# A change to a kernel

A Trainium2 kernel in raw Bass. Each change is traced through the code before it is run; then its result is given, and at the end why.

## The inputs

From the reference program:

~~~python
D_MODEL = 2048
BATCH = 1
SEQ = 128
DEPTH = 2
DEC_BATCH = 1
DEC_SEQ = 128
PAST_LEN = 128
GRID_W = 64
HEAD_DIM = 128
N_HEADS_A = D_MODEL // (2 * HEAD_DIM)
N_HEADS_B = D_MODEL // (2 * HEAD_DIM)
N_KV_B = max(1, N_HEADS_B // 4)
G_B = N_HEADS_B // N_KV_B
NA_ROWS = 8
NA_COLS = 16
WIN_B = 128
BLK = 128
D_RNN = D_MODEL
N_RG_BLOCKS = 16
RG_BLOCK = D_RNN // N_RG_BLOCKS
CONV_W = 4
CONV_PAD_L = 2
RG_C = 8.0
D_FF = 4 * D_MODEL
ROPE_BASE = 10000.0
EPS = 1e-6
NEG = -1e30
N_ATT_LAYERS = (DEPTH + 1) // 2
N_REC_LAYERS = DEPTH // 2
QA_W = N_HEADS_A * HEAD_DIM
QB_W = N_HEADS_B * HEAD_DIM
KVB_W = N_KV_B * HEAD_DIM
D_ATT_IN = 3 * QA_W + QB_W + 2 * KVB_W
D_ATT_OUT = QA_W + QB_W
kernel_name = "hybrid_diffusion_na_swa_rglru_step"
~~~

The reference program's inputs, by name, type and shape:

~~~text
x_prompt: float32 [1, 128, 2048]
x_sample: float32 [1, 128, 2048]
c: float32 [1, 2048]
cache_a_k: float32 [1, 1, 128, 8, 128]
cache_a_v: float32 [1, 1, 128, 8, 128]
cache_b_k: float32 [1, 1, 128, 2, 128]
cache_b_v: float32 [1, 1, 128, 2, 128]
state_rg_fwd: float32 [1, 1, 2048]
state_rg_bwd: float32 [1, 1, 2048]
c_ctx: float32 [2048]
w_ada: float32 [2, 2048, 12288]
b_ada: float32 [2, 12288]
g_pre_mix: float32 [2, 2048]
g_post_mix: float32 [2, 2048]
g_pre_ffn: float32 [2, 2048]
g_post_ffn: float32 [2, 2048]
w_att_in: float32 [1, 2048, 4608]
w_att_out: float32 [1, 2048, 2048]
sink_b: float32 [1, 2, 4]
rpb_a: float32 [1, 8, 15, 31]
w_rec_in: float32 [1, 2048, 4096]
conv_w: float32 [1, 4, 2048]
conv_b: float32 [1, 2048]
w_rg_a: float32 [1, 2, 16, 128, 128]
b_rg_a: float32 [1, 2, 2048]
w_rg_x: float32 [1, 2, 16, 128, 128]
b_rg_x: float32 [1, 2, 2048]
rg_lambda: float32 [1, 2, 2048]
w_rec_out: float32 [1, 2048, 2048]
w_ff1: float32 [2, 2048, 8192]
w_ff2: float32 [2, 8192, 2048]
~~~

## The kernel

This version passes the check below. Parts that the changes do not touch are left out, as marked.

~~~python
import concourse.bass as bass
from concourse import mybir
from contextlib import ExitStack
D = 2048
T = 128
NG = 2
P = 128
KC = D // P
FF = 4 * D
HD = 128
NA = 8
NKV = 2
QKV_W = 3 * NA * HD + NA * HD + 2 * NKV * HD
QA0, KA0, VA0, QB0, KB0, VB0 = 0, 1024, 2048, 3072, 4096, 4352
GRID_W = 64
RPB_ROWS, RPB_COLS = 15, 31
EPS = 1e-6
SCALE = float(HD) ** -0.5
BLK = 512
QKV_BLOCKS = QKV_W // BLK
TILE = 4
NRAW = 4
NSPLIT = 4
GELU_C = 0.7978845608028654
class Sweep:
    def __init__(self, name, n, mode, weight, col0, tiles, blocks, ada, ada_at, order, out, skew=True):
        self.name, self.n, self.mode = name, n, mode
        self.weight, self.col0 = weight, col0
        self.tiles, self.blocks = tiles, blocks
        self.ada, self.ada_at = ada, ada_at
        self.order = order
        self.out = out
        self.skew = skew
        self.halves = 2 * order.count("M")
        assert order.count("M") == tiles * blocks and len(order) % NRAW == 0
def plan(w):
    ma = "MA" * 4
    sweeps = [
        Sweep("ada0", 8, None, None, 0, 0, 0, "cols", (0, 0), "AAAA", None),
        Sweep("att_in_a", 4, "token", w["att_in"], 0, 4, 1, "gate", (0, 8), ma, "qkv"),
        Sweep("att_in_b", 5, "token", w["att_in"], 4, 4, 1, "cols", (0, 12), ma, "qkv"),
        Sweep("att_out_a", 3, "token", w["att_out"], 0, 4, 1, "cols", (0, 17), ma, "op"),
        Sweep("att_out_b", 1, "token", w["att_out"], 3, 4, 1, None, None, "MMMM", "op"),
        Sweep("ff1_0", 8, "feature", w["ff1_0"], 0, 4, 2, "cols", (1, 0), "MMA" * 4, "hidden"),
        Sweep("ff2_0", 4, "token", w["ff2_0"], 0, 16, 1, "gate", (0, 20), "MMA" * 4 + "M" * 8, "op", False),
        Sweep("rec_in_a", 4, "feature", w["rec_in"], 0, 4, 1, "gate", (1, 8), ma, "xr"),
        Sweep("rec_in_b", 4, "feature", w["rec_in"], 4, 4, 1, "cols", (1, 12), ma, "gr"),
        Sweep("rec_out", 4, "token", w["rec_out"], 0, 4, 1, "cols", (1, 16), ma, "op"),
        Sweep("ff1_1", 8, "feature", w["ff1_1"], 0, 4, 2, None, None, "M" * 8, "hidden"),
        Sweep("ff2_1", 4, "token", w["ff2_1"], 0, 16, 1, "gate", (1, 20), "MMA" * 4 + "M" * 8, "op", False),
    ]
    pos = half = ada = token = feature = gate = main = 0
    for s in sweeps:
        s.pos0, s.main0, s.half0, s.ada0, s.token0, s.feature0, s.gate0 = pos, main, half, ada, token, feature, gate
        pos += s.n * len(s.order)
        main += s.n * s.order.count("M")
        half += s.n * s.halves
        ada += s.n * bool(s.ada)
        gate += s.n * (s.ada == "gate")
        if s.mode == "token":
            token += s.n * s.blocks
        if s.mode == "feature":
            feature += s.n * s.blocks
    return sweeps
def hybrid_step(nc, A, out):
    fp32 = mybir.dt.float32
    fp32r = mybir.dt.float32r
    ALU = mybir.AluOpType
    ACT = mybir.ActivationFunctionType
    AX = mybir.AxisListType.X
    def tiles_of(w):
        return w.rearrange("(t c p) n -> t p c n", c=TILE, p=P)
    W = {
        "att_in": tiles_of(A["w_att_in"][0]), "att_out": tiles_of(A["w_att_out"][0]),
        "rec_in": tiles_of(A["w_rec_in"][0]), "rec_out": tiles_of(A["w_rec_out"][0]),
        "ff1_0": tiles_of(A["w_ff1"][0]), "ff1_1": tiles_of(A["w_ff1"][1]),
        "ff2_0": tiles_of(A["w_ff2"][0]), "ff2_1": tiles_of(A["w_ff2"][1]),
    }
    W_ada = [tiles_of(A["w_ada"][layer]) for layer in range(2)]
    S = {s.name: s for s in plan(W)}
    sweeps = list(S.values())
    for s in sweeps:
        s.early = {"att_in_a": 8, "att_out_a": 4, "ff1_0": 8, "rec_in_a": 8, "rec_out": 6, "ff1_1": 8}.get(s.name, 0)
    ctx = ExitStack()
    with ctx:
        def sb(name, shape, dt=fp32):
            return ctx.enter_context(nc.sbuf_tensor(name, shape, dt))
        def sem(name):
            return ctx.enter_context(nc.semaphore(name))
        raw = sb("raw", [P, NRAW, TILE, BLK])
        w_hi = sb("w_hi", [P, NSPLIT, 2, BLK], fp32r)
        w_lo = sb("w_lo", [P, NSPLIT, 2, BLK], fp32r)
        xt = sb("xt", [P, KC, 2 * NG * T], fp32r)
        x = sb("x", [P, NG, D])
        gate = sb("gate", [P, NG, D])
        R = sb("R", [P, 16384])
        cond = sb("cond", [P, KC, 32])
        ada_sum = sb("ada_sum", [P, BLK])
        ada_rows = sb("ada_rows", [P, BLK], fp32r)
        bias_rows = sb("bias_rows", [P, BLK])
        gain_rows = sb("gain_rows", [P, BLK])
        ada_cols = sb("ada_cols", [P, 2, KC, NG])
        ident = sb("ident", [P, P])
        flip = sb("flip", [P, P])
        sel = sb("sel", [P, 4])
        sel_r = sb("sel_r", [P, 2], fp32r)
        vec_a = sb("vec_a", [P, 96])
        vec_r = sb("vec_r", [P, 13 * KC])
        window = sb("window", [P, T])
        rope_cos = sb("rope_cos", [P, 64])
        rope_sin = sb("rope_sin", [P, 64])
        rpb = sb("rpb", [P, 4, T])
        th_a = rpb[:, :, :].rearrange("p (d h) t -> p d (h t)", d=2)
# ... lines 114 to 129 left out
        xc = R[:, 0:4096].rearrange("p (c g t) -> p c g t", g=NG, t=T)
        gr = R[:, 4096:8192].rearrange("p (c t) -> p c t", t=NG * T)
        w_rg = R[:, 8192:9216].rearrange("p (s k j) -> p s k j", s=2, k=4)
        xr = R[:, 9216:10240].rearrange("p (c g t) -> p c g t", c=4, g=NG)
# ... lines 134 to 156 left out
        ps = [ctx.enter_context(nc.psum_tensor(f"bank{i}", [P, BLK], fp32)) for i in range(8)]
        raw_landed = [sem(f"raw_landed{i}") for i in range(NRAW)]
        hi_ready = sem("hi_ready")
        lo_ready = sem("lo_ready")
# ... lines 161 to 192 left out
        lam_exp = sem("lam_exp")
        rg_ready = sem("rg_ready")
        x_ready = sem("x_ready")
        ssq_ready = sem("ssq_ready")
# ... lines 197 to 237 left out
        block = ctx.enter_context(nc.Block())
        def first(it):
            return isinstance(it, int) and it == 0
        RG_GATES_AT, RG_TANHS_AT, RG_DRIVE_AT, RG_SCAN_AT = (0, 2, 3, 5), (2, 3, 5, 7), (3, 4, 6, 7), (0, 1, 3, 5)
        NORM_BANKS = (6, 7, 5)
        PROB_BANKS = ((0, 1, 2), (0, 1, 2), (0, 1, 2), (5, 6, 7))
        NORM_BEFORE = ("att_in_a", "ff1_0", "rec_in_a", "ff1_1")
        NORM_ADA = {0: 8, 1: 20, 2: 28, 3: 44}
        def heads_of(i):
            if i < 2:
                return True, QA0 + i * BLK, KA0 + i * BLK, VA0 + i * BLK, 4 * i, 4
            return False, QB0 + (i - 2) * BLK, KB0 + (i - 2) * HD, VB0 + (i - 2) * HD, NA + i - 2, 1
        def stream(s, it, p):
            return p % NRAW, 16 * (s.pos0 // NRAW + it * (len(s.order) // NRAW) + p // NRAW + 1)
        def released(s, it, p):
# ... lines 253 to 265 left out
            return ada_used, TILE * b.ada0 + i * b.order.count("A") + b.order[:upto].count("A")
        def iterations(eng, s, body, before):
            body(s, 0, before)
            if s.n == 2:
                body(s, 1, (s, 0))
            elif s.n > 2:
                with eng.Fori(1, s.n) as it:
                    body(s, it, (s, it - 1))
            return s, s.n - 1
        class Steps:
            def __init__(self, eng, sem):
                self.eng, self.sem, self.n, self.ahead = eng, sem, 0, 0
            def __call__(self, ins):
                self.n += 1
                ins.then_inc(self.sem, 1)
                self.eng.wait_ge(self.sem, self.n + self.ahead)
        @block.sync
        def _(sp):
            def tiles(s, it, before):
                m = a = 0
                for p, kind in enumerate(s.order):
                    if kind == "M":
                        b, t = divmod(m, s.tiles)
                        w, col = s.weight[t], (s.col0 + it * s.blocks + b) * BLK
                        m += 1
                    else:
                        layer, col0 = s.ada_at
                        w, col = W_ada[layer][a], (col0 + it) * BLK
                        a += 1
                    if not isinstance(it, int):
                        col = sp.snap(col)
                    free = released(s, it, p)
                    if free:
                        sp.wait_ge(*free)
                    sp.dma_start(raw[:, p % NRAW, :, :], w[:, :, bass.ds(col, BLK)]).then_inc(raw_landed[p % NRAW], 16)
            sp.dma_start(stage[0:96, 0, :], A["vectors"][0:96, :]).then_inc(vec_a_landed, 16)
            sp.dma_start(ident[:, :], A["ident"]).then_inc(id_landed, 16)
# ... lines 303 to 306 left out
        def _(pool):
            def ada_loads(s, it, before):
                b = s.ada0 + it
                layer, col = s.ada_at
                if not isinstance(b, int) or b > 0:
                    pool.wait_ge(ada_row, b)
                src = A["b_ada"][layer:layer + 1, bass.ds((col + it) * BLK, BLK)]
                pool.dma_start(bias_rows[0:2 * NG, :], src.broadcast_to([2 * NG, BLK])).then_inc(bias_landed, 16)
                if s.ada == "gate":
                    name = "g_post_ffn" if col >= 20 else "g_post_mix"
                    pool.wait_ge(ada_fin, b)
                    src = A[name][layer:layer + 1, bass.ds(it * BLK, BLK)]
                    pool.dma_start(gain_rows[:, :], src.broadcast_to([P, BLK])).then_inc(gain_landed, 16)
            def rsqrt(n):
                pool.wait_ge(mean_ready, n)
                nc.gpsimd.tensor_tensor(rstd, mean, half_neg, ALU.pow).then_inc(rstd_ready, 1)
# ... lines 323 to 332 left out
            def load_rpb(quad):
                for r in range(2):
                    for rk in range(2):
                        at = 4 * quad * RPB_ROWS * RPB_COLS + (rk - r + 7) * RPB_COLS - 48
                        src = bass.AP(tensor=A["rpb_a"].tensor, offset=at,
                                      ap=[[1, GRID_W], [RPB_ROWS * RPB_COLS, 4], [1, GRID_W]])
                        pool.dma_start(rpb[GRID_W * r:GRID_W * (r + 1), :, GRID_W * rk:GRID_W * (rk + 1)], src)\
                            .then_inc(rpb_landed, 16)
# ... lines 341 to 359 left out
            pool.wait_ge(stored, 16 * 4)
            iterations(pool, S["ff1_0"], ada_loads, None)
            iterations(pool, S["ff2_0"], ada_loads, None)
            rsqrt(4)
            rsqrt(5)
            iterations(pool, S["rec_in_a"], ada_loads, None)
            def rg_loads(s, it, before):
                for j in range(4):
                    if not (first(it) and j < 2):
                        pool.wait_ge(gates_done, 4 * it + j - 1)
                    for k, name in enumerate(("w_rg_a", "w_rg_x")):
                        src = A[name][0, :, bass.ds(4 * it + j, 1), :, :].rearrange("d o k j -> k d (o j)")
                        pool.dma_start(w_rg[:, j % 2, 2 * k:2 * k + 2, :], src).then_inc(rg_landed[j % 2], 16)
                ada_loads(s, it, before)
            pool.wait_ge(xt_ready, 3 * KC // 2)
            iterations(pool, S["rec_in_b"], rg_loads, None)
            iterations(pool, S["rec_out"], ada_loads, None)
            rsqrt(6)
            rsqrt(7)
            pool.wait_ge(state_rows_ready, 1)
            pool.dma_start(out["new_rg_fwd"].rearrange("a b (n k) -> (a b n) k", k=P), state_rows[0:KC, :]).then_inc(stored, 16)
            pool.dma_start(out["new_rg_bwd"].rearrange("a b (n k) -> (a b n) k", k=P), state_rows[KC:2 * KC, :]).then_inc(stored, 16)
            iterations(pool, S["ff2_1"], ada_loads, None)
            rsqrt(8)
            for k in range(4):
                pool.wait_ge(x_ready, 12 + k + 1)
                g, c = divmod(k, 2)
                pool.dma_start(out["y_prompt" if g == 0 else "y_sample"][0][:, c * 1024:(c + 1) * 1024],
                               x[:, g, c * 1024:(c + 1) * 1024]).then_inc(stored, 16)
            pool.wait_ge(stored, 16 * 10)
        @block.tensor
        def _(pe):
            def ada_tile(s, it, p, a):
                slot, landed = stream(s, it, p)
                b = s.ada0 + it
                pe.wait_ge(raw_landed[slot], landed)
                if a == 0 and not (isinstance(b, int) and b == 0):
                    pe.wait_ge(ada_row, b)
                for j in range(TILE):
                    mm = nc.tensor.matmul(ps[4][32 * j:32 * j + 32, :], cond[:, TILE * a + j, :],
                                          raw[:, slot, j, :], start=(a == 0), stop=(a == TILE - 1))
                mm.then_inc(ada_used, 1)
            def ada_end(s, it):
                b = s.ada0 + it
                pe.wait_ge(ada_row, b + 1)
                if not (isinstance(b, int) and b == 0):
                    pe.wait_ge(ada_fin, b)
                if s.name == "rec_in_a" and isinstance(it, int) and it == s.n - 1:
                    pe.wait_ge(gates_read, 4)
                if s.ada == "cols":
                    for m in range(BLK // P):
                        mm = nc.tensor.matmul(ps[5][:, NG * m:NG * m + NG], ada_rows[:, m * P:(m + 1) * P],
                                              sel_r[:, :], start=True, stop=True)
                else:
                    for g in range(NG):
                        mm = nc.tensor.matmul(ps[5 + g][:, :], sel_r[:, g:g + 1].broadcast_to([P, P]),
                                              ada_rows[:, :], start=True, stop=True)
                mm.then_inc(ada_small, 1)
            def token_half(s, h, g, hh, begin, end):
                for k in range(2):
                    c = (2 * hh + k) % KC
                    hi = xt[:, c, g * T:(g + 1) * T]
                    lo = xt[:, c, (NG + g) * T:(NG + g + 1) * T]
                    o = ps[g][:, :]
                    nc.tensor.matmul(o, hi, w_hi[:, h, k, :], start=(begin and k == 0), stop=False)
                    nc.tensor.matmul(o, hi, w_lo[:, h, k, :], start=False, stop=False)
                    mm = nc.tensor.matmul(o, lo, w_hi[:, h, k, :], start=False, stop=(end and k == 1))
                return mm
            def feature_half(s, h, m, hh, begin, end):
                for k in range(2):
                    c = (2 * hh + k) % KC
                    nc.tensor.matmul(ps[m][:, :], w_hi[:, h, k, m * P:(m + 1) * P], xt[:, c, :],
                                     start=(begin and k == 0), stop=False)
                    mm = nc.tensor.matmul(ps[m][:, 0:NG * T], w_lo[:, h, k, m * P:(m + 1) * P],
                                          xt[:, c, 0:NG * T], start=False, stop=(end and k == 1))
                return mm
            def rg_gates(it, j):
                n = 4 * it + j
                pe.wait_ge(rg_landed[j % 2], 32 * (2 * it + j // 2 + 1))
                pe.wait_ge(conv_ready, n + 1)
                if not (first(it) and j == 0):
                    pe.wait_ge(gates_read, n)
                if not first(it) and j == 0:
                    pe.wait_ge(ada_fin, S["rec_in_b"].ada0)
                for k in range(4):
                    at = (k % 2) * NG * T
                    mm = nc.tensor.matmul(ps[6 + k // 2][:, at:at + NG * T], w_rg[:, j % 2, k, :],
                                          xc[:, bass.ds(n, 1), :, :].rearrange("p o g t -> p (o g) t"), start=True, stop=True)
                mm.then_inc(gates_done, 1)
            def body(s, it, before):
                lanes = NG if s.mode == "token" else BLK // P
                m = a = 0
                for p, kind in enumerate(s.order):
                    if kind == "A":
                        ada_tile(s, it, p, a)
                        a += 1
                        if s.mode is None and a == 1 and before and before[0].ada:
                            ada_end(*before)
                        continue
                    b, t = divmod(m, s.tiles)
                    blk = it * s.blocks + b
                    for q in range(2):
                        hh = 2 * t + q
                        h = 2 * m + q
                        n = s.half0 + it * s.halves + h
                        if first(it) and s.name == "att_out_a" and hh == 2:
                            att_values(3)
                        if first(it) and b == 0 and s.name in NORM_BEFORE and hh + 3 < KC // 2:
                            turn_normed(NORM_BEFORE.index(s.name), hh + 3, hh + 4)
                        if first(it) and b == 0 and s.xt_ready is not None:
                            s_, base, per = s.xt_ready
                            pe.wait_ge(s_, base + hh // per + 1)
                        if s.out == "gr" and hh in RG_GATES_AT:
                            rg_gates(it, RG_GATES_AT.index(hh))
                        pe.wait_ge(lo_ready, n + 1)
                        if t == s.tiles - 1:
                            continue
                        for lane in range(lanes):
                            if hh == 0:
                                bank_free(s, blk, lane)
                            if s.mode == "token":
                                mm = token_half(s, h % NSPLIT, lane, hh, hh == 0, False)
                            else:
                                mm = feature_half(s, h % NSPLIT, lane, hh, hh == 0, False)
                        mm.then_inc(half_used, 1)
                    if t == s.tiles - 1:
                        for lane in range(lanes):
                            for q in range(2):
                                hh, h = 2 * t + q, 2 * m + q
                                if s.mode == "token":
                                    mm = token_half(s, h % NSPLIT, lane, hh, False, q == 1)
                                else:
                                    mm = feature_half(s, h % NSPLIT, lane, hh, False, q == 1)
                                if lane == lanes - 1:
                                    mm.then_inc(half_used, 1)
                                elif q == 1:
                                    mm.then_inc(g0_done if s.mode == "token" else chunk_done, 1)
                    m += 1
                    if m == (3 if s.out == "gr" else 2) and before and before[0].ada and before[0].skew:
                        ada_end(*before)
                    if not s.skew and m == 11:
                        ada_end(s, it)
            def bank_free(s, blk, lane):
                if s.mode == "token":
                    n = NG * (s.token0 + blk) - NG + lane + 1
                    if s.out == "qkv":
                        if not (first(blk) and s.token0 == 0):
                            pe.wait_ge(out_read_act, n)
                    elif not (first(blk) and s.name == "att_out_a"):
                        pe.wait_ge(out_read_dve, n - NG * QKV_BLOCKS)
                    if first(blk) and lane == 0 and s.feature0:
                        pe.wait_ge(chunk_read, 4 * s.feature0)
                else:
                    if not (first(blk) and s.feature0 == 0):
                        pe.wait_ge(chunk_read, 4 * (s.feature0 + blk) - 4 + lane + 1)
                    if first(blk) and lane == 0:
                        pe.wait_ge(out_read_dve, NG * (s.token0 - QKV_BLOCKS))
            def turn_normed(n, j0, j1):
                pe.wait_ge(diag_ready, n + 1)
                for j in range(j0, j1):
                    if j == 2:
                        pe.wait_ge(ada_fin, NORM_ADA[n])
                    if j >= 3:
                        pe.wait_ge(mod_ready, n * KC // 2 + j - 2)
                    for c in range(2):
                        for g in range(NG):
                            at = (c * NG + g) * T
                            mm = nc.tensor.matmul(ps[NORM_BANKS[j % 3]][:, at:at + T], x[:, g, (2 * j + c) * P:(2 * j + c + 1) * P],
                                                  diag[:, g, :], start=True, stop=True)
                    mm.then_inc(turned, 1)
            def att_turn(i):
                near, q0, k0, _, h0, nk = heads_of(i)
                if i == 0:
                    pe.wait_ge(out_read_act, NG * QKV_BLOCKS)
                    pe.wait_ge(cache_landed, 16 * 4)
                    pe.wait_ge(const_landed, 16 * 5)
                if i >= 2:
                    pe.wait_ge(heads_ready, i - 1)
                    pe.wait_ge(roped, 3)
                if i in (1, 2):
                    pe.wait_ge(bias_used, i)
                for g in range(NG):
                    for j in range(4):
                        nc.tensor.transpose(ps[g][:, j * T:(j + 1) * T], qkv[:, g, q0 + j * HD:q0 + (j + 1) * HD], ident[:, :])
                for j in range(nk):
                    for g in range(NG):
                        o = ps[2 + g][:, j * T:(j + 1) * T]
                        nc.tensor.transpose(o, qkv[:, g, k0 + j * HD:k0 + (j + 1) * HD], ident[:, :])
                    mm = nc.tensor.transpose(ps[4][:, j * T:(j + 1) * T], ctx_k[:, h0 + j, :], ident[:, :])
                mm.then_inc(qk_turned, 1)
            def att_scores(i):
                near = heads_of(i)[0]
                pe.wait_ge(qk_copied_act, i + 1)
                pe.wait_ge(qk_copied_dve, i + 1)
                for j in range(4):
                    kj = j if near else 0
                    for bank, g, keys in ((5, 0, k_t[:, 0, kj, :]), (6, 1, k_t[:, 1, kj, :]), (7, 1, ck_t[:, kj, :])):
                        mm = nc.tensor.matmul(ps[bank][:, j * T:(j + 1) * T], q_t[:, g, j, :], keys, start=True, stop=True)
                if near:
                    pe.wait_ge(rpb_landed, 16 * 4 * (i + 1))
                    mm = nc.tensor.matmul(ps[4][:, :], flip[:, :], rpb[:, :, :], start=True, stop=True)
                mm.then_inc(scores_done, 1)
            def att_values(i):
                _, q0, _, v0, h0, nk = heads_of(i)
                own_p, own_s, context = (ps[b] for b in PROB_BANKS[i])
                pe.wait_ge(probs_ready, i + 1)
                for j in range(4):
                    nc.tensor.transpose(own_p[:, j * T:(j + 1) * T], prob_p[:, j, :], ident[:, :])
                    nc.tensor.transpose(own_s[:, j * T:(j + 1) * T], prob_s[:, j, 0:T], ident[:, :])
                    mm = nc.tensor.transpose(context[:, j * T:(j + 1) * T], prob_s[:, j, T:2 * T], ident[:, :])
                mm.then_inc(probs_turned, 1)
                pe.wait_ge(probs_copied_act, i + 1)
                pe.wait_ge(probs_copied_dve, i + 1)
                for j in range(nk):
                    n = 4 * T // nk
                    cols = slice(j * n, (j + 1) * n)
                    keys = slice(q0 + j * n, q0 + (j + 1) * n)
                    vj = slice(v0 + j * HD, v0 + (j + 1) * HD)
                    nc.tensor.matmul(ps[3][:, cols], qkv[:, 0, vj], qkv[:, 0, keys], start=True, stop=True)
                    nc.tensor.matmul(ps[2][:, cols], qkv[:, 1, vj], qkv[:, 1, keys], start=True, stop=False)
                    mm = nc.tensor.matmul(ps[2][:, cols], ctx_v[:, h0 + j, :],
                                          pc_t[:, j * (4 // nk):(j + 1) * (4 // nk), :], start=False, stop=True)
                mm.then_inc(pv_done, 1)
            for s in sweeps:
                s.xt_ready = None
            S["att_in_a"].xt_ready = (xt_ready, 0, 1)
            S["att_out_a"].xt_ready = (heads_ready, 0, 2)
            S["ff1_0"].xt_ready = (xt_ready, KC // 2, 1)
            S["rec_in_a"].xt_ready = (xt_ready, 2 * KC // 2, 1)
            S["rec_out"].xt_ready = (y_split, 0, 1)
            S["ff1_1"].xt_ready = (xt_ready, 3 * KC // 2, 1)
            pe.wait_ge(vec_a_landed, 16)
            pe.wait_ge(id_landed, 32)
            nc.tensor.transpose(ps[5][:, 0:96], stage[0:96, 0, :], ident[0:96, 0:96]).then_inc(vec_turned, 1)
            pe.wait_ge(vec_r_landed, 32)
            nc.tensor.transpose(ps[6][:, 0:112], stage[0:112, 1, :], ident[0:112, 0:112])
            nc.tensor.transpose(ps[6][:, 112:208], stage[0:96, 2, :], ident[0:96, 0:96]).then_inc(vec_turned, 1)
            pe.wait_ge(vec_ready, 2)
            pe.wait_ge(cond_ready, 1)
            pe.wait_ge(sel_ready, 1)
            last = iterations(pe, S["ada0"], body, None)
            ada_end(*last)
            turn_normed(0, 0, 3)
            last = iterations(pe, S["att_in_a"], body, None)
            last = iterations(pe, S["att_in_b"], body, last)
            ada_end(*last)
            att_turn(0)
            att_scores(0)
            for i in range(3):
                att_turn(i + 1)
                att_scores(i + 1)
                att_values(i)
            last = iterations(pe, S["att_out_a"], body, None)
            last = iterations(pe, S["att_out_b"], body, last)
            turn_normed(1, 0, 3)
            last = iterations(pe, S["ff1_0"], body, None)
            last = iterations(pe, S["ff2_0"], body, last)
            turn_normed(2, 0, 3)
            last = iterations(pe, S["rec_in_a"], body, None)
            last = iterations(pe, S["rec_in_b"], body, last)
            ada_end(*last)
            last = iterations(pe, S["rec_out"], body, None)
            pe.wait_ge(scanned, KC)
            nc.tensor.matmul(ps[6][0:2 * KC, 0:P], states, ident[:, :], start=True, stop=True).then_inc(states_turned, 1)
            ada_end(*last)
            pe.wait_ge(state_rows_ready, 1)
            turn_normed(3, 0, 3)
            last = iterations(pe, S["ff1_1"], body, None)
            last = iterations(pe, S["ff2_1"], body, last)
        @block.scalar
        def _(act):
            def split(s, it, h):
                n = s.half0 + it * s.halves + h
                t, q = divmod(h, 2)
                p = [i for i, k in enumerate(s.order) if k == "M"][t]
                slot, landed = stream(s, it, p)
                if s.tiles == 16:
                    if first(it):
                        act.wait_ge(hidden_ready, hidden0[s.name] + 2 * h + 2)
                if q == 0:
                    act.wait_ge(raw_landed[slot], landed)
                if not isinstance(n, int) or n >= NSPLIT:
                    act.wait_ge(half_used, n - NSPLIT + 1)
                if s.tiles == 16:
                    c = 2 * h % KC
                    nc.scalar.activation(xt[:, c:c + 2, 0:NG * T], hidden[:, 2 * h:2 * h + 2, :], ACT.Copy)
                nc.scalar.activation(w_hi[:, h % NSPLIT, :, :], raw[:, slot, 2 * q:2 * q + 2, :], ACT.Copy)\
                    .then_inc(hi_ready, 1)
            def split_early(name, h0, h1):
                for h in range(h0, h1):
                    split(S[name], 0, h)
            def out_ready(s, blk, g):
                if g == 0:
                    act.wait_ge(g0_done, s.token0 + blk + 1)
                else:
                    act.wait_ge(half_used, s.half0 + (blk + 1) * 2 * s.tiles)
            def token_out(s, blk, g):
                out_ready(s, blk, g)
                if s.out == "qkv":
                    nc.scalar.activation(qkv[:, g, bass.ds((s.col0 + blk) * BLK, BLK)], ps[g][:, :], ACT.Copy)\
                        .then_inc(out_read_act, 1)
                else:
                    act.wait_ge(out_read_act, NG * (s.token0 + blk) + g)
                    nc.scalar.activation(ps[7][:, :], ps[g][:, :], ACT.Square,
                                         accum_out=ssq[:, g, bass.ds(s.col0 + blk, 1)]).then_inc(out_read_act, 1)
            def feature_out(s, blk, m):
                if m < 3:
                    act.wait_ge(chunk_done, 3 * (s.feature0 + blk) + m + 1)
                else:
                    act.wait_ge(half_used, s.half0 + (blk + 1) * 2 * s.tiles)
                dst = hidden[:, bass.ds(4 * (s.col0 + blk) + m, 1), :]
                if s.out == "xr":
                    dst = gel[:, m:m + 1, :]
                    if m == 0 and not first(blk):
                        act.wait_ge(conv_ready, 4 * blk)
                nc.scalar.activation(dst, ps[m][:, NG * T:2 * NG * T].rearrange("p (o t) -> p o t", o=1), ACT.Copy)\
                    .then_inc(lo_copied, 1)
            def rg_tanhs(it, j):
                n = 4 * it + j
                steps.n, steps.ahead = 0, n * 2
                act.wait_ge(gates_done, n + 1)
                if not first(it):
                    act.wait_ge(scanned, n - 3)
                for d in range(2):
# ... lines 684 to 692 left out
            def rg_roots(it):
                act.wait_ge(gates_read, 4 * it + 4)
                flat = root.rearrange("p c d n -> p (c d n)")
                nc.scalar.activation(flat, flat, ACT.Sqrt).then_inc(roots_ready, 1)
            def gelu_squares(blk):
                act.wait_ge(chunk_read, 4 * (S["rec_in_b"].feature0 + blk) + 4)
                if first(blk):
                    act.wait_ge(conv_ready, KC)
                else:
                    act.wait_ge(y_ready, blk)
                nc.scalar.activation(gel, gr[:, bass.ds(4 * blk, 4), :], ACT.Square,
                                     scale=(0.044715 * GELU_C) ** 0.5).then_inc(gelu_square, 1)
            def gelu_tanhs(blk):
                act.wait_ge(gelu_arg, blk + 1)
                nc.scalar.activation(gel, gel, ACT.Tanh).then_inc(gelu_tanh, 1)
            def body(s, it, before):
                for b in range(s.blocks):
                    last = (s, it * s.blocks + b - 1) if b else (before and (before[0], before[1] * before[0].blocks + before[0].blocks - 1))
                    for hh in range(2 * s.tiles):
                        h = b * 2 * s.tiles + hh
                        if not (first(it) and h < s.early):
                            split(s, it, h)
                        if last and last[0].mode == "token" and hh == 1:
                            for g in range(NG):
                                token_out(*last, g)
                        if last and last[0].mode == "feature" and hh == 1:
                            for m in range(4):
                                feature_out(*last, m)
                        if s.out == "gr":
                            if last[0] is s and hh == 3:
                                gelu_squares(last[1])
# ... lines 724 to 729 left out
            def flush(last):
                s, it = last
                blk = it * s.blocks + s.blocks - 1
                if s.mode == "token":
                    for g in range(NG):
                        token_out(s, blk, g)
                else:
                    for m in range(4):
                        feature_out(s, blk, m)
            def squares_of_x(n):
                for k in range(4):
                    g, c = divmod(k, 2)
                    if n == 0:
                        act.wait_ge(x_landed, 32)
                    else:
                        act.wait_ge(x_ready, 4 * (n - 1) + k + 1)
                    nc.scalar.activation(junk[:, k, :], x[:, g, c * 1024:(c + 1) * 1024], ACT.Square,
                                         accum_out=ssq_x[:, g, c:c + 1]).then_inc(ssq_ready, 1)
            def norm(n, ahead, h0):
                for j in range(KC // 2):
                    if j >= h0:
                        split_early(ahead, j, j + 1)
                    act.wait_ge(mod_ready, n * KC // 2 + j + 1)
                    nc.scalar.activation(xt[:, 2 * j:2 * j + 2, 0:NG * T],
                                         h_mod[:, j % 2].rearrange("p c g t -> p c (g t)"), ACT.Copy).then_inc(mod_hi, 1)
            def att_copy_qk(i):
                n = heads_of(i)[5] * T
                act.wait_ge(qk_turned, i + 1)
                nc.scalar.activation(q_t[:, 0].rearrange("p h t -> p (h t)"), ps[0][:, :], ACT.Copy)
                nc.scalar.activation(k_t[:, 0].rearrange("p h t -> p (h t)")[:, 0:n], ps[2][:, 0:n], ACT.Copy)\
                    .then_inc(qk_copied_act, 1)
            def att_scale(i):
                act.wait_ge(scores_done, i + 1)
                nc.scalar.activation(prob_s[:, :, T:2 * T], ps[7][:, :].rearrange("p (h t) -> p h t", h=4), ACT.Copy, scale=SCALE)
                if i >= 2:
                    nc.scalar.activation(prob_s[:, :, 0:T], ps[6][:, :].rearrange("p (h t) -> p h t", h=4), ACT.Copy, scale=SCALE)
                nc.scalar.activation(prob_p.rearrange("p h t -> p (h t)"), ps[5][:, :], ACT.Copy, scale=SCALE).then_inc(scores_scaled, 1)
            def att_exp(i):
                act.wait_ge(max_ready, i + 1)
                if i >= 2:
                    nc.scalar.activation(sink_e, sink_e, ACT.Exp)
                for g, pr in ((0, prob_p), (1, prob_s)):
                    for j in range(4):
                        e = nc.scalar.activation(pr[:, j, :], pr[:, j, :], ACT.Exp, bias=mx[:, g, j:j + 1],
                                                 accum_out=den[:, g, j:j + 1])
                e.then_inc(exp_done, 1)
            def att_copy_probs(i):
                q0 = heads_of(i)[1]
                act.wait_ge(probs_turned, i + 1)
                nc.scalar.activation(qkv[:, 0, q0:q0 + BLK], ps[PROB_BANKS[i][0]][:, :], ACT.Copy).then_inc(probs_copied_act, 1)
            def att_heads(i):
                act.wait_ge(pv_done, i + 1)
                for g in range(NG):
                    e = nc.scalar.activation(xt[:, 4 * i:4 * i + 4, g * T:(g + 1) * T],
                                             ps[3 - g][:, :].rearrange("p (h t) -> p h t", h=4), ACT.Copy)
                e.then_inc(heads_hi, 1)
# ... lines 786 to 797 left out
            flush(last)
            att_copy_qk(0)
            split_early("att_out_a", 2, 4)
            att_scale(0)
            att_exp(0)
            att_copy_qk(1)
            for i in range(4):
                att_copy_probs(i)
                if i < 3:
                    att_scale(i + 1)
                att_heads(i)
                if i < 3:
                    att_exp(i + 1)
                if i < 2:
                    att_copy_qk(i + 2)
            last = iterations(act, S["att_out_a"], body, None)
            last = iterations(act, S["att_out_b"], body, last)
            split_early("ff1_0", 0, 2)
            flush(last)
            split_early("ff1_0", 2, 4)
            squares_of_x(1)
            norm(1, "ff1_0", 4)
            last = iterations(act, S["ff1_0"], body, None)
            last = iterations(act, S["ff2_0"], body, last)
            split_early("rec_in_a", 0, 2)
            flush(last)
            split_early("rec_in_a", 2, 4)
            squares_of_x(2)
            norm(2, "rec_in_a", 4)
            last = iterations(act, S["rec_in_a"], body, None)
            last = iterations(act, S["rec_in_b"], body, last)
            split_early("rec_out", 0, 2)
            flush(last)
            split_early("rec_out", 2, 4)
            gelu_squares(3)
            for pair in range(KC // 2):
                if pair == 6:
                    gelu_tanhs(3)
                    split_early("rec_out", 4, 6)
                act.wait_ge(y_ready, pair // 2 + 1)
                nc.scalar.activation(xt[:, 2 * pair:2 * pair + 2, 0:NG * T],
                                     xc[:, 2 * pair:2 * pair + 2].rearrange("p c g t -> p c (g t)"), ACT.Copy)\
                    .then_inc(y_hi, 1)
            last = iterations(act, S["rec_out"], body, None)
            split_early("ff1_1", 0, 2)
            flush(last)
            split_early("ff1_1", 2, 4)
            squares_of_x(3)
            norm(3, "ff1_1", 4)
            last = iterations(act, S["ff1_1"], body, None)
            last = iterations(act, S["ff2_1"], body, last)
            flush(last)
        @block.vector
        def _(dve):
            steps = Steps(dve, dve_step)
            V = nc.vector
            def split(s, it, h):
                n = s.half0 + it * s.halves + h
                t, q = divmod(h, 2)
                slot = [i for i, k in enumerate(s.order) if k == "M"][t] % NRAW
                dve.wait_ge(hi_ready, n + 1)
                if s.tiles == 16:
                    c = 2 * h % KC
                    V.tensor_tensor(xt[:, c:c + 2, NG * T:2 * NG * T], hidden[:, 2 * h:2 * h + 2, :],
                                    xt[:, c:c + 2, 0:NG * T].bitcast(fp32), ALU.subtract)
                V.tensor_tensor(w_lo[:, h % NSPLIT, :, :], raw[:, slot, 2 * q:2 * q + 2, :],
                                w_hi[:, h % NSPLIT, :, :].bitcast(fp32), ALU.subtract).then_inc(lo_ready, 1)
            def split_early(name, h0, h1):
                for h in range(h0, h1):
                    split(S[name], 0, h)
            def token_out(s, blk, g):
                if s.out == "op":
                    dve.wait_ge(out_read_act, NG * (s.token0 + blk) + g + 1)
                    dst = gate[:, g, bass.ds((s.col0 + blk) * BLK, BLK)]
                    V.tensor_tensor(dst, ps[g][:, :], dst, ALU.mult).then_inc(out_read_dve, 1)
            def feature_out(s, blk, m):
                n = 4 * (s.feature0 + blk) + m
                dve.wait_ge(lo_copied, n + 1)
                dst = hidden[:, bass.ds(4 * (s.col0 + blk) + m, 1), :].rearrange("p o t -> p (o t)")
                if s.out == "xr":
                    dst = gel[:, m, :]
                V.tensor_tensor(dst, ps[m][:, 0:NG * T], dst, ALU.add).then_inc(chunk_read, 1)
                if s.out == "hidden":
                    dve.wait_ge(chunk_read, n + 1)
                    V.scalar_tensor_tensor(out=dst, in0=dst, scalar=0.0, in1=dst, op0=ALU.max, op1=ALU.mult)\
                        .then_inc(hidden_ready, 1)
            def ada_rows_out(s, it):
                b = s.ada0 + it
                dve.wait_ge(ada_used, TILE * (b + 1))
                dve.wait_ge(bias_landed, 16 * (b + 1))
                if not (isinstance(b, int) and b == 0):
                    dve.wait_ge(ada_small, b)
                V.tensor_tensor(ada_sum[:, :], ps[4][:, :], bias_rows[:, :], ALU.add).then_inc(ada_step, 1)
# ... lines 891 to 895 left out
            def ada_store(s, it):
                b = s.ada0 + it
                dve.wait_ge(ada_small, b + 1)
                if s.ada == "cols":
                    base = s.ada_at[1] - (12 if s.ada_at[1] >= 12 else 0)
                    flat = ada_cols[:, :, :, :].rearrange("p a c g -> p (a c g)")
                    V.tensor_copy(flat[:, bass.ds((base + it) * 4 * NG, 4 * NG)], ps[5][:, 0:4 * NG]).then_inc(ada_fin, 1)
                else:
                    dve.wait_ge(gain_landed, 16 * (s.gate0 + it + 1))
                    for g in range(NG):
                        e = V.tensor_tensor(gate[:, g, bass.ds(it * BLK, BLK)], ps[5 + g][:, :], gain_rows[:, :], ALU.mult)
                    e.then_inc(ada_fin, 1)
            def body(s, it, before):
                if s.mode is None:
                    if before:
                        ada_store(*before)
                    ada_rows_out(s, it)
                    return
                for b in range(s.blocks):
                    last = (s, it * s.blocks + b - 1) if b else (before and (before[0], before[1] * before[0].blocks + before[0].blocks - 1))
                    for hh in range(2 * s.tiles):
                        h = b * 2 * s.tiles + hh
                        if not (first(it) and h < s.early):
                            split(s, it, h)
                        if last and last[0].mode == "token" and hh == 1:
# ... lines 921 to 927 left out
                        if last and last[0].out == "xr" and hh == 3:
                            convolve(last[1])
                        if s.out == "gr":
                            if last[0] is s and hh in RG_SCAN_AT:
                                rg_scan(last[1], RG_SCAN_AT.index(hh))
# ... lines 933 to 936 left out
                            if last[0] is s and hh == 6:
                                outputs(last[1])
                        if before and before[0].ada and before[0].skew and b == 0:
                            if hh == 1:
                                ada_rows_out(*before)
                            if hh == 7:
                                ada_store(*before)
                        if not s.skew and hh == 19:
                            ada_rows_out(s, it)
                        if not s.skew and hh == 25:
                            ada_store(s, it)
            def gate_of(s, blk):
                return {"att_out_a": 12, "att_out_b": 12, "ff2_0": S["ff2_0"].ada0 + blk + 1,
                        "rec_out": S["rec_in_a"].ada0 + 4, "ff2_1": S["ff2_1"].ada0 + blk + 1}[s.name]
            def flush(last):
                s, it = last
                blk = it * s.blocks + s.blocks - 1
                if s.mode == "token":
                    if s.out == "op":
                        dve.wait_ge(ada_fin, gate_of(s, blk))
                    for g in range(NG):
                        token_out(s, blk, g)
                else:
                    for m in range(4):
                        feature_out(s, blk, m)
            def mean_of(sums, b):
                steps(V.tensor_reduce(mean, sums, AX, ALU.add))
                V.tensor_scalar(mean, mean, 1.0 / D, EPS, ALU.mult, ALU.add).then_inc(mean_ready, 1)
            def residual(n, ahead=None):
                dve.wait_ge(out_read_dve, NG * (blocks_done[n] - QKV_BLOCKS))
                mean_of(ssq, 4)
                if ahead:
                    split_early(ahead, 2, 3)
                dve.wait_ge(rstd_ready, 2 * n)
                for k in range(4):
                    g, c = divmod(k, 2)
                    cols = slice(c * 1024, (c + 1) * 1024)
                    V.scalar_tensor_tensor(out=x[:, g, cols], in0=gate[:, g, cols], scalar=rstd[:, g:g + 1],
                                           in1=x[:, g, cols], op0=ALU.mult, op1=ALU.add).then_inc(x_ready, 1)
            def norm_scale(n, ahead, h):
                dve.wait_ge(ssq_ready, 4 * (n + 1))
                mean_of(ssq_x, 2)
                split_early(ahead, h, h + 1)
                dve.wait_ge(rstd_ready, 2 * n + 1)
                for g in range(NG):
                    e = V.tensor_scalar(diag[:, g, :], ident[:, :], rstd[:, g:g + 1], None, ALU.mult)
                e.then_inc(diag_ready, 1)
            def norm(n, gain, ahead, h0):
                dve.wait_ge(ada_fin, NORM_ADA[n])
                steps(V.scalar_tensor_tensor(out=gs, in0=ada_cols[:, 1], scalar=1.0,
                                             in1=vec_a[:, gain:gain + KC].unsqueeze(2).broadcast_to([P, KC, NG]),
                                             op0=ALU.add, op1=ALU.mult))
                def rest(j):
                    dve.wait_ge(mod_hi, n * KC // 2 + j + 1)
                    V.tensor_tensor(xt[:, 2 * j:2 * j + 2, NG * T:2 * NG * T],
                                    h_mod[:, j % 2].rearrange("p c g t -> p c (g t)"),
                                    xt[:, 2 * j:2 * j + 2, 0:NG * T].bitcast(fp32), ALU.subtract).then_inc(xt_ready, 1)
                for j in range(KC // 2):
                    dve.wait_ge(turned, n * KC // 2 + j + 1)
                    if j >= 2:
                        dve.wait_ge(xt_ready, n * KC // 2 + j - 1)
                    for c in range(2):
                        for g in range(NG):
                            at = (c * NG + g) * T
                            e = V.tensor_scalar(h_mod[:, j % 2, c, g, :], ps[NORM_BANKS[j % 3]][:, at:at + T],
                                                gs[:, 2 * j + c, g:g + 1], ada_cols[:, 0, 2 * j + c, g:g + 1],
                                                ALU.mult, ALU.add)
                    e.then_inc(mod_ready, 1)
                    if j:
                        rest(j - 1)
                    if j >= h0:
                        split_early(ahead, j, j + 1)
                rest(KC // 2 - 1)
# ... lines 1010 to 1023 left out
            def att_copy_qk(i):
                n = heads_of(i)[5] * T
                dve.wait_ge(qk_turned, i + 1)
                V.tensor_copy(q_t[:, 1].rearrange("p h t -> p (h t)"), ps[1][:, :])
                V.tensor_copy(k_t[:, 1].rearrange("p h t -> p (h t)")[:, 0:n], ps[3][:, 0:n])
                V.tensor_copy(ck_t.rearrange("p h t -> p (h t)")[:, 0:n], ps[4][:, 0:n]).then_inc(qk_copied_dve, 1)
# ... lines 1030 to 1046 left out
            def att_norm(i):
                dve.wait_ge(exp_done, i + 1)
                if i >= 2:
                    steps(V.tensor_tensor(den, den, sink_e, ALU.add))
                steps(V.reciprocal(den, den))
                V.tensor_tensor(prob_p, prob_p, den[:, 0, :].unsqueeze(2).broadcast_to([P, 4, T]), ALU.mult)
                V.tensor_tensor(prob_s, prob_s, den[:, 1, :].unsqueeze(2).broadcast_to([P, 4, 2 * T]), ALU.mult)\
                    .then_inc(probs_ready, 1)
            def att_copy_probs(i):
                q0 = heads_of(i)[1]
                dve.wait_ge(probs_turned, i + 1)
                V.tensor_copy(qkv[:, 1, q0:q0 + BLK], ps[PROB_BANKS[i][1]][:, :])
                V.tensor_copy(pc_t.rearrange("p h t -> p (h t)"), ps[PROB_BANKS[i][2]][:, :]).then_inc(probs_copied_dve, 1)
            def att_heads(i):
                dve.wait_ge(heads_hi, i + 1)
                for g in range(NG):
                    e = V.tensor_tensor(xt[:, 4 * i:4 * i + 4, (NG + g) * T:(NG + g + 1) * T],
                                        ps[3 - g][:, :].rearrange("p (h t) -> p h t", h=4),
                                        xt[:, 4 * i:4 * i + 4, g * T:(g + 1) * T].bitcast(fp32), ALU.subtract)
                e.then_inc(heads_ready, 1)
            def decay_rates():
                lam = vec_r[:, LAM:LAM + 2 * KC]
                L = [lam_t[:, a, :] for a in range(6)]
# ... lines 1070 to 1084 left out
                V.tensor_scalar(vec_r[:, H0:H0 + 2 * KC], vec_r[:, H0:H0 + 2 * KC], 2.0, None, ALU.mult)
                V.tensor_scalar(lam, L[5], 2.0, None, ALU.mult).then_inc(rg_ready, 1)
            def convolve(blk):
                def param(base, m):
                    return vec_r[:, bass.ds(base + 4 * blk + m, 1)]
                def wait_taps(k):
                    dve.wait_ge(conv_step, 3 * blk + k)
                dve.wait_ge(chunk_read, 4 * (S["rec_in_a"].feature0 + blk) + 4)
                xs = [xr[:, m] for m in range(4)]
                ys = [xc[:, bass.ds(4 * blk + m, 1)].rearrange("p o g t -> p (o g) t") for m in range(4)]
# ... lines 1095 to 1110 left out
            def rg_drive(it, j):
                n = 4 * it + j
                drive_steps.n, drive_steps.ahead = 0, 2 * n
                dve.wait_ge(gates_read, n + 1)
                x_c = xc[:, bass.ds(n, 1)].rearrange("p o g t -> p o (g t)").broadcast_to([P, 2, NG * T])
                v = drive[:, j]
                drive_steps(V.scalar_tensor_tensor(out=v, in0=v, scalar=1.0, in1=x_c, op0=ALU.add, op1=ALU.mult))
                drive_steps(V.scalar_tensor_tensor(out=v, in0=decay[:, j], scalar=1.0, in1=v, op0=ALU.add, op1=ALU.mult))
# ... lines 1119 to 1135 left out
            def gelu_arguments(blk):
                dve.wait_ge(gelu_square, blk + 1)
                V.scalar_tensor_tensor(out=gel, in0=gel, scalar=GELU_C, in1=gr[:, bass.ds(4 * blk, 4), :],
                                       op0=ALU.add, op1=ALU.mult).then_inc(gelu_arg, 1)
            def outputs(blk):
                dve.wait_ge(gelu_tanh, blk + 1)
                V.scalar_tensor_tensor(out=gel, in0=gel, scalar=1.0, in1=gr[:, bass.ds(4 * blk, 4), :],
                                       op0=ALU.add, op1=ALU.mult).then_inc(gelu_ready, 1)
                dve.wait_ge(gelu_ready, blk + 1)
                dve.wait_ge(scanned, 4 * blk + 4)
                y = xc[:, bass.ds(4 * blk, 4)].rearrange("p c g t -> p c (g t)")
                V.scalar_tensor_tensor(out=y, in0=gel, scalar=0.25, in1=y, op0=ALU.mult, op1=ALU.mult)\
                    .then_inc(y_ready, 1)
# ... lines 1149 to 1242 left out
_OUTS = [("y_prompt", (1, T, D)), ("y_sample", (1, T, D)),
# ... lines 1244 to 1246 left out
_WHOLE = ["x_prompt", "x_sample", "cache_a_k", "cache_a_v", "cache_b_k", "cache_b_v", "w_ada", "b_ada",
# ... lines 1248 to 1266 left out
def kernel(**inputs):
# ... lines 1268 to 1277 left out
    arrays, A, out = {}, {}, {}
    for name, a in host.items():
        arrays[f"in_{name}"] = a
        A[name] = nc.dram_tensor(f"in_{name}", a.shape, mybir.dt.from_np(a.dtype), kind="ExternalInput").ap()
    for name, shape in _OUTS:
        out[name] = nc.dram_tensor(f"out_{name}", shape, mybir.dt.float32, kind="ExternalOutput").ap()
# ... lines 1284 to 1287 left out
~~~

## The check

Each version is built for the chip and then run in the instruction-level simulator with its race detector on. The run must end, and the outputs must be finite and agree with the reference within bounds. A version can fail by a data race, a semaphore race, a deadlock, NaN or inf, wrong values, a read of memory that it has not written, or a refusal by the build. The simulator fills memory that was never written with NaN and refuses most reads of bytes that still belong to an earlier tile. The race detector takes semaphore waits and drains, with what follows from them, as order. Queue order serves between TensorE's matmuls and transposes, except in the row-tile case below; on another engine it does not order a compute instruction's write after an earlier compute instruction's read, whatever the distance. It also counts as data races, when nothing orders them, two engines on one PSUM bank and 32-partition quadrant, reads included; two matmuls from different row tiles of one tiling mode into one bank and quadrant; and two Pool instructions in which different Q7 cores both read or both write the same 16 partitions, the cores being counted from each operand's start partition. A wait on an engine's compute instruction covers its earlier compute instructions. Most reads of SBUF or PSUM bytes last written under another tensor's name are refused, padding included.

## Change 1, to the kernel above

~~~diff
--- before.py
+++ after.py
@@ -495,7 +495,7 @@
                                 elif q == 1:
                                     mm.then_inc(g0_done if s.mode == "token" else chunk_done, 1)
                     m += 1
-                    if m == (3 if s.out == "gr" else 2) and before and before[0].ada and before[0].skew:
+                    if m == (2 if s.out == "gr" else 2) and before and before[0].ada and before[0].skew:
                         ada_end(*before)
                     if not s.skew and m == 11:
                         ada_end(s, it)
~~~

### Trace

1. The diff has one hunk, in the TensorE `body`. For `s.out == "gr"` the threshold at which `ada_end(*before)` is issued goes from `m == 3` to `m == 2`. Other sweeps already used 2. Touched: the position of the `ada_end` waits (`ada_row`, `ada_fin`, `gates_read`), its matmuls into `ps[5]` or `ps[5]`/`ps[6]`, and the increment of `ada_small`, all relative to `rg_gates` (banks 6 and 7, `gates_done`) and `half_used`. No buffer, shape or operand changes.

2. Which sweep is affected. Only `rec_in_b` has out "gr": n=4, tiles=4, blocks=1, order "MA"*4, half-steps hh 0..7. `RG_GATES_AT` is (0, 2, 3, 5). With M index t, hh is 2t and 2t+1. m becomes 1 after hh 0,1; 2 after hh 2,3; 3 after hh 4,5.
   Queue before the change: gates j=0 at hh 0, j=1 at hh 2, j=2 at hh 3, j=3 at hh 5, then `ada_end`.
   Queue now: gates j=0, 1, 2, then `ada_end` after hh 3, then later hh 4 and gates j=3 at hh 5.

3. First trip, it=0. `iterations(pe, S["rec_in_a"], body, None)` returns `s, s.n - 1`, which is (rec_in_a, 3), and that is passed as `before`. It has ada "gate" and the default skew True, so the condition holds at m=2. In `ada_end(rec_in_a, 3)`: `pe.wait_ge(ada_row, b + 1)` with b = ada0+3, `pe.wait_ge(ada_fin, b)`, then `if s.name == "rec_in_a" and isinstance(it, int) and it == s.n - 1: pe.wait_ge(gates_read, 4)`. Here it is the Python int 3 and s.n is 4, so the last wait is emitted.

4. Are the first two waits satisfiable at the new place? `ada_row` for that block comes from the Vector `ada_rows_out(*before)` at hh==1 of rec_in_b. It needs `ada_used` of rec_in_a's A tiles, already issued on TensorE, and the bias load. The Vector queue reaches hh 1 after splits whose inputs TensorE has already released. The internals of `ada_rows_out` are partly left out, but its printed waits do not depend on the moved code. `ada_fin` at b concerns the earlier block, stored during rec_in_a's last body. Both appear reachable.

5. Can `gates_read` reach 4 there? Consumers fix its unit. `rg_gates(it, j)` does `pe.wait_ge(gates_read, n)` with n = 4*it+j, `rg_drive` waits `gates_read, n + 1`, and `rg_roots` waits `gates_read, 4 * it + 4`. So each chunk n contributes one count, the fourth being chunk 3. The increment itself sits in the left-out part of `rg_tanhs`, but the printed opening of that routine is `act.wait_ge(gates_done, n + 1)`. For n=3 that is `gates_done` ≥ 4.

6. Who raises `gates_done`? The printed TensorE line is `mm.then_inc(gates_done, 1)` at the end of each `rg_gates`. By hh 3 the calls j=0, 1, 2 have been issued, so the value stops at 3. The fourth increment belongs to `rg_gates(0, 3)` at hh 5, behind `ada_end` in the same TensorE program. An engine cannot pass its own wait to reach it.

7. Could the count be met otherwise, for example by a different chunk counting twice? If each chunk gave two counts, `rg_gates` j=1 waiting for 1 could pass with chunk 0 half read, and the gate matmuls would overwrite banks still in use. The thresholds n, n+1 and 4*it+4 all agree on one per chunk. ScalarE's tanh calls for chunks 0, 1, 2 give 3, and the call for chunk 3 waits on `gates_done` 4. The cycle is: TensorE at `gates_read` ≥ 4, ScalarE at `gates_done` ≥ 4, and the producer of the latter behind the former.

8. Middle and last trips, it=1..3. `before` is (rec_in_b, it-1), whose name is not rec_in_a, so no `gates_read` wait is emitted. Ada is "cols", which writes only `ps[5][:, 0:8]`, away from gate banks 6 and 7 and from feature banks 0 to 3. The trailing `ada_end(*last)` is unchanged. These trips would have no bank quarrel from the move, but they are never reached.

9. Would a race surface before the stall? Ahead of the new wait the TensorE instructions are those of the passing version in the same order. The moved writes to `ps[5]` and `ps[6]` stand behind the wait that cannot be met, so they never execute and cannot collide with ScalarE's reads of bank 6.

10. Forecast: the unsatisfied wait on `gates_read` 4 in rec_in_b's first body occurs on every schedule, with TensorE and ScalarE waiting on each other and the remaining engines stalling behind them. A deadlock is expected, with no earlier fault found.

Verdict before the run: it deadlocks (chance of passing: 2 in 100).

### Result

The version deadlocked.

~~~text
DeadlockException: Deadlock detected!
simulate(): machine quiescent with 52 timeline(s) still parked — deadlock:
  core 0 I-12306: parked on SemWait { wait: SyncWait { sync_type: semaphore, id: 169, ant_name: Some("gates_read"), wait_mode: sem_ge_imm, wait_value: Some(4), wait_reg: None }, receive_overhead_ns: 7 }
  core 0 I-13869: parked on SemWait { wait: SyncWait { sync_type: semaphore, id: 168, ant_name: Some("gates_done"), wait_mode: sem_ge_reg, wait_value: None, wait_reg: Some("Pool_tmp_1726") }, receive_overhead_ns: 8 }
  core 0 I-5493: parked on SemWait { wait: SyncWait { sync_type: semaphore, id: 169, ant_name: Some("gates_read"), wait_mode: sem_ge_imm, wait_value: Some(4), wait_reg: None }, receive_overhead_ns: 29 }
[cut]
~~~

## Trying a fix

Steps 5 to 7 found this fault. I-12306 and I-5493 park on `gates_read` at 4, and I-13869 on `gates_done` at a register value; the rest is cut. Repair: count three reads, and order `ada_store` before chunk 3 reuses `ps[6]`.

~~~diff
--- before.py
+++ after.py
@@ -406,5 +406,5 @@
                     pe.wait_ge(ada_fin, b)
                 if s.name == "rec_in_a" and isinstance(it, int) and it == s.n - 1:
-                    pe.wait_ge(gates_read, 4)
+                    pe.wait_ge(gates_read, 3)
                 if s.ada == "cols":
                     for m in range(BLK // P):
@@ -440,5 +440,5 @@
                 if not (first(it) and j == 0):
                     pe.wait_ge(gates_read, n)
-                if not first(it) and j == 0:
+                if first(it) and j == 3:
                     pe.wait_ge(ada_fin, S["rec_in_b"].ada0)
                 for k in range(4):
@@ -940,5 +940,5 @@
                             if hh == 1:
                                 ada_rows_out(*before)
-                            if hh == 7:
+                            if hh == (5 if s.out == "gr" else 7):
                                 ada_store(*before)
                         if not s.skew and hh == 19:
~~~

Three chunks are issued before `ada_end`, so 3 is reachable and frees bank 6. Chunk 3 then waits for `ada_fin`, which protects Vector's read of that bank. Leaving `ada_store` at hh 7 would likely put it behind `rg_drive(0, 3)` and close a new cycle; hh 5 needs only `ada_end` and earlier splits. Left-out body lines are the remaining risk, chiefly another wait at hh 5, but the printed placements favour a pass. Chance of passing: 88 in 100.

The patched version passed the check.

The pass confirms that the cycle is gone with `ada_end` still at `m == 2`; the patch was not run on a chip. It cures the fault. Chunk 3's gates now wait for `ada_store`, an overlap given up for the bank. "needs only `ada_end` and earlier splits" is false: `ada_store` also waits on `gain_landed`. Placing `rg_drive(0, 3)` at hh 7 guessed at left-out lines, and no run tested the hh 5 hunk alone.

## Why change 1 failed

The deciding rule comes from the code: an increment cannot arrive when it depends on an instruction behind the unmet wait in the same engine's program. Before the change, `m == 3` put `ada_end` after hh 5, behind chunk 3's gates, and the next gates into `ps[6]`, those of chunk 4, waited on `ada_fin`. A chip would hang too (not run). The Trainium skill's page "Debugging Trainium Hangs" names unsatisfiable semaphore waits as a cause of hangs.

The trace in hindsight. The forecast of change 1 was right. Steps 3 and 6 decided it, and both hold. Step 5 rests on a left-out increment in `rg_tanhs`, inferred from its consumers' thresholds; the waits parked on `gates_read` at 4 agree with it. Step 4 leaned on the printed part of `ada_rows_out`. The patched version keeps `ada_end` at the same place and runs to the end, so the `ada_row` and `ada_fin` waits can be met there, which settles that doubt. The printed message does not show ScalarE's wait: I-13869 compares `gates_done` with the register `Pool_tmp_1726`, which fits Pool's `pool.wait_ge(gates_done, 4 * it + j - 1)` inside its loop, while ScalarE's first-trip wait for chunk 3 is for a constant 4. Step 10's pairing of TensorE with ScalarE therefore comes from the code.

To carry over. When a wait moves earlier in one engine's program, count the increments that same engine has already issued towards it, following the chain through the other engines, and compare with the awaited value on each trip that emits the wait; here that is the first. If the awaited value is then lowered, check what orders the next use of the same bank.
